# Moving the low-part subtraction of the first 64 gated-activation blocks from GpSimd to the Vector engine, with the waits that go with it

A Trainium2 kernel in raw Bass, reviewed for correctness before it was run.

## The reference

~~~python
import math
import jax, jax.numpy as jnp
from jax import lax
import numpy as np
D_MODEL = 1024
BATCH = 1
SEQ = 256
DEPTH = 2
ATTN_HEADS = 8
HEAD_DIM = 64
ATTN_WIDTH = ATTN_HEADS * HEAD_DIM
CONV_GROUPS = 8
CONV_WIDTH = D_MODEL - ATTN_WIDTH
CONV_KERNEL = 31
MIX_IN = 3 * ATTN_WIDTH + 2 * CONV_WIDTH
ROPE_THETA = 10000.0
MOBA_BLOCK = 256
MOBA_TOPK = 3
MOBA_Q_CHUNK = 32
PEER_HEADS = 8
PEER_NKEYS = 128
PEER_EXPERTS = PEER_NKEYS * PEER_NKEYS
PEER_QDIM = 256
PEER_HALF = PEER_QDIM // 2
PEER_TOPK = 16
PEER_TOK_CHUNK = 128
DEEPNORM_ALPHA = (2 * DEPTH) ** 0.25
DEEPNORM_BETA = (8 * DEPTH) ** -0.25
LN_EPS = 1e-5
kernel_name = "hymba_moba_conformer_peer_deepnorm"
def layer_norm(x, g, b):
    xf = x.astype(jnp.float32)
    mu = jnp.mean(xf, axis=-1, keepdims=True)
    xc = xf - mu
    var = jnp.mean(xc * xc, axis=-1, keepdims=True)
    y = xc * lax.rsqrt(var + LN_EPS) * g.astype(jnp.float32) + b.astype(jnp.float32)
    return y.astype(x.dtype)
def rope_tables(S):
    pos = jnp.arange(S, dtype=jnp.float32)
    inv = jnp.power(ROPE_THETA, -jnp.arange(0, HEAD_DIM, 2, dtype=jnp.float32) / HEAD_DIM)
    ang = pos[:, None] * inv[None, :]
    return jnp.cos(ang), jnp.sin(ang)
def apply_rope(t, cos, sin):
    tf = t.astype(jnp.float32)
    half = HEAD_DIM // 2
    t1, t2 = tf[..., :half], tf[..., half:]
    out = jnp.concatenate([t1 * cos - t2 * sin, t2 * cos + t1 * sin], axis=-1)
    return out.astype(t.dtype)
def split_heads(t, B, S):
    return t.reshape(B, S, ATTN_HEADS, HEAD_DIM).transpose(0, 2, 1, 3)
def moba_attention(q, k, v):
    B, H, S, Dh = q.shape
    nb = -(-S // MOBA_BLOCK)
    sp = nb * MOBA_BLOCK
    pad = ((0, 0), (0, 0), (0, sp - S), (0, 0))
    kb = jnp.pad(k, pad).reshape(B, H, nb, MOBA_BLOCK, Dh)
    vb = jnp.pad(v, pad).reshape(B, H, nb, MOBA_BLOCK, Dh)
    k_mean = jnp.mean(kb.astype(jnp.float32), axis=3)
    gate = jnp.einsum('bhsd,bhnd->bhsn', q.astype(jnp.float32), k_mean)
    q_blk = jnp.arange(S) // MOBA_BLOCK
    fully_past = jnp.arange(nb)[None, :] < q_blk[:, None]
    gate = jnp.where(fully_past, gate, -jnp.inf)
    n_sel = max(1, min(MOBA_TOPK, nb - 1))
    sel_score, sel_idx = lax.top_k(gate, n_sel)
    sel_valid = jnp.isfinite(sel_score)
    nc = S // MOBA_Q_CHUNK
    scale = HEAD_DIM ** -0.5
    b_ix = jnp.arange(B)[:, None, None, None]
    h_ix = jnp.arange(H)[None, :, None, None]
    def to_chunks(a):
        a = a.reshape(B, H, nc, MOBA_Q_CHUNK, *a.shape[3:])
        return jnp.moveaxis(a, 2, 0)
    def chunk_fn(args):
        q_c, idx_c, valid_c, start = args
        k_sel = kb[b_ix, h_ix, idx_c]
        v_sel = vb[b_ix, h_ix, idx_c]
        own = start // MOBA_BLOCK
        k_own = lax.dynamic_index_in_dim(kb, own, axis=2, keepdims=False)
        v_own = lax.dynamic_index_in_dim(vb, own, axis=2, keepdims=False)
        s_sel = jnp.einsum('bhqd,bhqrpd->bhqrp', q_c, k_sel,
                           preferred_element_type=jnp.float32) * scale
        s_sel = jnp.where(valid_c[..., None], s_sel, -jnp.inf)
        s_sel = s_sel.reshape(B, H, MOBA_Q_CHUNK, n_sel * MOBA_BLOCK)
        q_pos = start + jnp.arange(MOBA_Q_CHUNK)
        k_pos = own * MOBA_BLOCK + jnp.arange(MOBA_BLOCK)
        s_own = jnp.einsum('bhqd,bhpd->bhqp', q_c, k_own,
                           preferred_element_type=jnp.float32) * scale
        s_own = jnp.where(k_pos[None, :] <= q_pos[:, None], s_own, -jnp.inf)
        p = jax.nn.softmax(jnp.concatenate([s_sel, s_own], axis=-1), axis=-1).astype(v.dtype)
        p_sel = p[..., :n_sel * MOBA_BLOCK].reshape(B, H, MOBA_Q_CHUNK, n_sel, MOBA_BLOCK)
        p_own = p[..., n_sel * MOBA_BLOCK:]
        return (jnp.einsum('bhqrp,bhqrpd->bhqd', p_sel, v_sel)
                + jnp.einsum('bhqp,bhpd->bhqd', p_own, v_own))
    starts = jnp.arange(nc, dtype=jnp.int32) * MOBA_Q_CHUNK
    out = lax.map(chunk_fn, (to_chunks(q), to_chunks(sel_idx), to_chunks(sel_valid), starts))
    return jnp.moveaxis(out, 0, 2).reshape(B, H, S, Dh)
def conformer_conv(a, gate, w, b, g, beta):
    u = a * jax.nn.sigmoid(gate)
    u = lax.conv_general_dilated(u, w[:, None, :], window_strides=(1,),
                                 padding=[(CONV_KERNEL - 1, 0)],
                                 dimension_numbers=('NWC', 'WIO', 'NWC'),
                                 feature_group_count=CONV_WIDTH) + b
    return jax.nn.silu(layer_norm(u, g, beta))
def peer_ffn(x, w_q, sub_keys, u_tab, v_tab):
    B, S, D = x.shape
    q = (x @ w_q).reshape(B, S, PEER_HEADS, 2, PEER_HALF)
    s = jnp.einsum('bshcd,hckd->bshck', q, sub_keys, preferred_element_type=jnp.float32)
    top_s, top_i = lax.top_k(s, PEER_TOPK)
    comb = top_s[..., 0, :, None] + top_s[..., 1, None, :]
    comb = comb.reshape(B, S, PEER_HEADS, PEER_TOPK * PEER_TOPK)
    best_s, best_c = lax.top_k(comb, PEER_TOPK)
    i1 = jnp.take_along_axis(top_i[..., 0, :], best_c // PEER_TOPK, axis=-1)
    i2 = jnp.take_along_axis(top_i[..., 1, :], best_c % PEER_TOPK, axis=-1)
    expert = (i1 * PEER_NKEYS + i2).reshape(B, S, PEER_HEADS * PEER_TOPK)
    gates = jax.nn.softmax(best_s, axis=-1).reshape(B, S, PEER_HEADS * PEER_TOPK).astype(x.dtype)
    nc = S // PEER_TOK_CHUNK
    def to_chunks(a):
        a = a.reshape(B, nc, PEER_TOK_CHUNK, *a.shape[2:])
        return jnp.moveaxis(a, 1, 0)
    def chunk_fn(args):
        x_c, e_c, g_c = args
        u = u_tab[e_c]
        h = jax.nn.gelu(jnp.einsum('bcd,bced->bce', x_c, u), approximate=False)
        return jnp.einsum('bce,bced->bcd', g_c * h, v_tab[e_c])
    y = lax.map(chunk_fn, (to_chunks(x), to_chunks(expert), to_chunks(gates)))
    return jnp.moveaxis(y, 0, 1).reshape(B, S, D)
def setup_inputs(seed: int = 0) -> dict:
    key = jax.random.key(seed)
    ks = jax.random.split(key, 16)
    f32 = jnp.float32
    x = jax.random.normal(ks[0], (BATCH, SEQ, D_MODEL), f32)
    col_scale = jnp.concatenate([
        jnp.ones((2 * ATTN_WIDTH,), f32),
        jnp.full((ATTN_WIDTH,), DEEPNORM_BETA, f32),
        jnp.ones((2 * CONV_WIDTH,), f32)])
    w_in = jax.random.normal(ks[1], (DEPTH, D_MODEL, MIX_IN), f32) * D_MODEL ** -0.5 * col_scale
    conv_w = jax.random.normal(ks[2], (DEPTH, CONV_KERNEL, CONV_WIDTH), f32) * CONV_KERNEL ** -0.5
    conv_b = 0.01 * jax.random.normal(ks[3], (DEPTH, CONV_WIDTH), f32)
    conv_ln_g = 1.0 + 0.01 * jax.random.normal(ks[4], (DEPTH, CONV_WIDTH), f32)
    conv_ln_b = 0.01 * jax.random.normal(ks[5], (DEPTH, CONV_WIDTH), f32)
    w_out = jax.random.normal(ks[6], (DEPTH, D_MODEL, D_MODEL), f32) * D_MODEL ** -0.5 * DEEPNORM_BETA
    ln1_g = 1.0 + 0.01 * jax.random.normal(ks[7], (DEPTH, D_MODEL), f32)
    ln1_b = 0.01 * jax.random.normal(ks[8], (DEPTH, D_MODEL), f32)
    peer_wq = jax.random.normal(ks[9], (DEPTH, D_MODEL, PEER_HEADS * PEER_QDIM), f32) * D_MODEL ** -0.5
    peer_keys = jax.random.normal(ks[10], (DEPTH, PEER_HEADS, 2, PEER_NKEYS, PEER_HALF), f32) * PEER_HALF ** -0.5
    peer_u = jax.random.normal(ks[11], (DEPTH, PEER_EXPERTS, D_MODEL), f32) * D_MODEL ** -0.5
    peer_v = jax.random.normal(ks[12], (DEPTH, PEER_EXPERTS, D_MODEL), f32) * DEEPNORM_BETA
    ln2_g = 1.0 + 0.01 * jax.random.normal(ks[13], (DEPTH, D_MODEL), f32)
    ln2_b = 0.01 * jax.random.normal(ks[14], (DEPTH, D_MODEL), f32)
    return {"x": x, "w_in": w_in, "conv_w": conv_w, "conv_b": conv_b,
            "conv_ln_g": conv_ln_g, "conv_ln_b": conv_ln_b, "w_out": w_out,
            "ln1_g": ln1_g, "ln1_b": ln1_b, "peer_wq": peer_wq, "peer_keys": peer_keys,
            "peer_u": peer_u, "peer_v": peer_v, "ln2_g": ln2_g, "ln2_b": ln2_b}
def reference(x, w_in, conv_w, conv_b, conv_ln_g, conv_ln_b, w_out, ln1_g, ln1_b,
              peer_wq, peer_keys, peer_u, peer_v, ln2_g, ln2_b):
    B, S, _ = x.shape
    cos, sin = rope_tables(S)
    cuts = [ATTN_WIDTH, 2 * ATTN_WIDTH, 3 * ATTN_WIDTH, 3 * ATTN_WIDTH + CONV_WIDTH]
    for l in range(DEPTH):
        proj = x @ w_in[l]
        q, k, v, a, g = jnp.split(proj, cuts, axis=-1)
        q = apply_rope(split_heads(q, B, S), cos, sin)
        k = apply_rope(split_heads(k, B, S), cos, sin)
        attn = moba_attention(q, k, split_heads(v, B, S))
        attn = attn.transpose(0, 2, 1, 3).reshape(B, S, ATTN_WIDTH)
        conv = conformer_conv(a, g, conv_w[l], conv_b[l], conv_ln_g[l], conv_ln_b[l])
        mixed = jnp.concatenate([attn, conv], axis=-1) @ w_out[l]
        x = layer_norm(DEEPNORM_ALPHA * x + mixed, ln1_g[l], ln1_b[l])
        ffn = peer_ffn(x, peer_wq[l], peer_keys[l], peer_u[l], peer_v[l])
        x = layer_norm(DEEPNORM_ALPHA * x + ffn, ln2_g[l], ln2_b[l])
    return x
_drawn_inputs = setup_inputs
def setup_inputs(seed=0):
    import zlib
    import numpy as np
    out = dict(_drawn_inputs(seed))
    spreads = {}
    factors = {'conv_b': 2.841, 'conv_ln_g': 3.419, 'conv_ln_b': 3.476}
    for name, (base, spread) in spreads.items():
        noise = np.random.default_rng([zlib.crc32(name.encode()), seed]).standard_normal(out[name].shape)
        drawn = base * np.exp(spread * noise) if base else spread * noise
        out[name] = __import__('jax').numpy.asarray(drawn.astype(out[name].dtype))
    for name, factor in factors.items():
        out[name] = (out[name] * factor).astype(out[name].dtype)
    return out
~~~

## The kernel before

This version passed the check below.

Parts that the change does not touch are left out, as marked.

~~~python
from contextlib import ExitStack
import numpy as np
import concourse.bass as bass
from concourse import mybir
P = 128
SEQ, D, DEPTH = 256, 1024, 2
HEADS, DH = 8, 64
AW = HEADS * DH
CW = D - AW
TAPS = 31
PH, NK, TOPK = 8, 128, 16
HC = 2 * PH
ALPHA = (2 * DEPTH) ** 0.25
EPS = 1e-5
SCALE = DH ** -0.5
MASKED = -1e30
LOWEST = -3e38
TT = SEQ // P
KC = D // P
CT = CW // P
PAIRS = HEADS // 2
HALF = D // 2
# ... lines 23 to 28 left out
TILES = V0 + NK
RING = 4
HALF_TILES = U0 + NK - WQ0
UNITS = HALF_TILES // 2
RAW_RING, UNIT_SLOTS, UNIT_SEMS = 8, 8, 4
EARLY = 4
QP_BANKS = 3
BOUND_UNIT = 2.0 ** -26
LEAST = 2.0 ** -100
EXPONENT = 0x7F800000
LN_REACH = float(D) ** 0.5
HI_LEAD, LO_LEAD = 3, 2
WHI_LEAD, WLO_LEAD = 2, 1
GROUP = 8
GROUPS = SEQ // GROUP
GROUP_TILES = NK // 2 // GROUPS
TURN_GROUPS = RING // GROUP_TILES
TABLE_BLOCKS = 6
SHIFTS, SHIFTED = 4, 3
STRIP = P // SHIFTS
WINDOW = 288
TAP_STEPS = (2, 8, 8)
assert SHIFTS * TAP_STEPS[-1] == TAPS + 1
PE_SHARE = SHIFTS * TAP_STEPS[0]
REACH = [SHIFTS * (steps - 1) + SEQ for steps in TAP_STEPS]
assert max(REACH) + SHIFTS - 1 <= WINDOW
PER_CHUNK = TAPS + 3
TOTALS = CW // STRIP
DVE_TAPS = ((0, 0, 4, 3, 4, 4, 4, 3), (4, 6, 4, 6, 2, 0, 6, 4))
assert sum(map(sum, DVE_TAPS)) == 2 * TAPS - PE_SHARE
PROBS_RING = 4
TURNS = NK // RING
LAST = TURNS - 1
TOP_GROUPS = 4
SUM_BEHIND = 4
AT_START, AT_NORM = (20, 4), (0, 44)
AHEAD_CLOCK, AT_NORM_AHEAD = (5, 26), (0, 0)
KEEP_X = 5
CONV_BEHIND = 5
SCORE_GROUPS = HC // TOP_GROUPS
PAIR_HEADS = 2
EXP_TURN, CHOSEN_TURN = 11, 13
G_TURN = TURNS // 2
A_RESTS = ((1, 1, 1, 1), (1, 1, 1, 0)) * 4
B_RESTS = ((1, 1, 1, 1),) * 4
C_RESTS = (0, 1, 0, 1, 0, 1, 0, 1) * 2
MATCH_SUMS = 4
V_TILES = NK // 2
V_GROUPS = V_TILES // RING
V_TURN = TURNS - V_GROUPS
V_RAW_GROUPS, V_SLOTS = 3, 4
V_RAW = V_RAW_GROUPS * RING
V_AHEAD = 2
X_ADDED_AT = (5, 6)
PARTS = 2
GATE_UNIT = 2.0 ** 15
SEG = NK // 2
WIDE, NARROW = 4, 4
WIDE_SUMS = WIDE * TOPK
SUMS = WIDE_SUMS + (TOPK - WIDE) * NARROW
assert (WIDE + 1) * (NARROW + 1) > TOPK
DVE_STEPS = 431
class Signal:
    def __init__(self, ctx, nc, name, per_layer, unit=1, primed=0):
        self.sem = ctx.enter_context(nc.semaphore(name))
# ... lines 94 to 115 left out
def build(nc, x_in, stream, keys_t, conv_p, ln_p, rope, causal, x1_dram, out):
    f32, f32r, u32, bf16, f16 = (mybir.dt.float32, mybir.dt.float32r, mybir.dt.uint32,
                                 mybir.dt.bfloat16, mybir.dt.float16)
    ALU, ACT = mybir.AluOpType, mybir.ActivationFunctionType
    X = mybir.AxisListType.X
    ds = bass.ds
    ctx = ExitStack()
    with ctx:
# ... lines 124 to 248 left out
        bank = [ctx.enter_context(nc.psum_tensor(f"bank{n}", [P, 512], f32)) for n in range(8)]
# ... lines 250 to 329 left out
        act_held = ctx.enter_context(nc.semaphore("act_held"))
        pe_held = ctx.enter_context(nc.semaphore("pe_held"))
        dve_held = ctx.enter_context(nc.semaphore("dve_held"))
        pool_held = ctx.enter_context(nc.semaphore("pool_held"))
        dve_steps = ctx.enter_context(nc.semaphore("dve_steps"))
# ... lines 335 to 364 left out
        def _(sp):
# ... lines 366 to 376 left out
            for layer in range(DEPTH):
                first = layer * turns
                if layer:
                    sp.wait_ge(*tile_used(layer - 1, TILES))
                sp.dma_start(conv_sb[:, :, :], conv_p[ds(layer * P, P), :]).then_inc(*conv_in.one)
                for s in range(SHIFTS):
                    column = (CT - SHIFTED) * PER_CHUNK + s
# ... lines 384 to 414 left out
                def load_v(m):
                    n = V0 + V_TILES + m
                    if m < V_RAW:
                        sp.wait_ge(*wlo_done(layer, 8 + RING * (m + 1)))
                    else:
                        sp.wait_ge(*lo_done[n % RING](layer, (n - V_RAW) // RING + 1))
                    sp.dma_start(v_raw_of(m), stream[ds((layer * TILES + n) * P, P), :])\
                      .then_inc(*v_in[m // 2 % (V_RAW // 2)].one)
                slow = V_TILES - 2 * V_RAW
                with sp.Fori(first + V0 // RING, first + (V0 + slow) // RING) as turn:
                    for j in range(RING):
                        load(turn, turn, j)
                for m in range(slow, V_TILES):
                    turn = first + (V0 + m) // RING
                    load(turn, turn, m % RING)
                    if m % 2 == 0:
                        load_v((m - slow) // 2)
                for m in range(V_RAW, V_TILES):
                    load_v(m)
                if layer + 1 < DEPTH:
                    for j in range(RING):
                        before = V0 + V_TILES - RING + j
                        sp.wait_ge(*lo_done[j](layer, before // RING + 1))
                        sp.dma_start(raw[:, j, :], stream[ds(((layer + 1) * TILES + j) * P, P), :])\
                          .then_inc(*raw_in[j].one)
            for t in range(TT):
# ... lines 441 to 445 left out
            sp.wait_ge(*out_done(0, 2 * TT))
        @block.gpsimd
        def _(pool):
            nc.gpsimd.iota(iota[:, :], pattern=[[1, P]], base=0, channel_multiplier=0,
                           allow_small_or_imprecise_dtypes=True)
            nc.gpsimd.memset(ones[:, :], 1.0 / CW)
            nc.gpsimd.memset(tri_f[:, :], 0.0)
            nc.gpsimd.memset(ident[:, :], 0.0).then_inc(*pool_setup.one)
            pool.wait_ge(*pool_setup(0, 1))
            nc.gpsimd.affine_select(out=tri_f[:, :], in_=tri_f[:, :], compare_op=ALU.is_ge,
                                    fill=MASKED, base=0, pattern=[[-1, P]], channel_multiplier=1)
            nc.gpsimd.affine_select(out=ident[:, :], in_=ident[:, :], compare_op=ALU.not_equal,
                                    fill=1.0, base=0, pattern=[[-1, P]], channel_multiplier=1)\
              .then_inc(*consts_made.one)
            def diagonal(s):
                return ident[:, s * STRIP:(s + 1) * STRIP]
            pool.wait_ge(*consts_made(0, 1))
            nc.gpsimd.tensor_tensor(strip_sum[:, :], diagonal(0), diagonal(1), ALU.add)\
              .then_inc(*strips_summed.one)
            pool.wait_ge(*strips_summed(0, 1))
            nc.gpsimd.tensor_tensor(strip_part[:, :], strip_sum[:, :], diagonal(2), ALU.add)\
              .then_inc(*strips_summed.one)
            pool.wait_ge(*strips_summed(0, 2))
            nc.gpsimd.tensor_tensor(strip_sum[:, :], strip_part[:, :], diagonal(3), ALU.add)\
              .then_inc(*strips_summed.one)
            for layer in range(DEPTH):
                def unit_to_half(q):
                    slot = slice(q % UNIT_SLOTS, q % UNIT_SLOTS + 1)
                    pool.wait_ge(*bound_made(layer, q + 1))
                    nc.gpsimd.tensor_scalar(whole_number(to_half[:, slot]),
                                            whole_number(bound[:, slot]), -1.0, float(191 << 23),
                                            ALU.mult, ALU.add).then_inc(*unit_made.one)
                unit_to_half(0)
                pool.wait_ge(*peaks_found(layer, 2))
                nc.gpsimd.tensor_scalar(w_unit[:, 0:1], x_peak[:, 0:1], x_peak[:, 1:2], LEAST,
                                        ALU.add, ALU.max).then_inc(*w_made.one)
                nc.gpsimd.tensor_scalar(x_peak[:, 2:3], x_peak[:, 0:1], LN_REACH, x_peak[:, 1:2],
                                        ALU.mult, ALU.add).then_inc(*x_unit.one)
                pool.wait_ge(*x_unit(layer, 1))
                nc.gpsimd.tensor_scalar(x_peak[:, 3:4], x_peak[:, 2:3], LEAST, None, ALU.max)\
                  .then_inc(*x_unit.one)
                pool.wait_ge(*x_power(layer, 1))
                nc.gpsimd.tensor_scalar(whole_number(x_peak[:, 5:6]), whole_number(x_peak[:, 4:5]),
                                        -1.0, float(268 << 23), ALU.mult, ALU.add)\
                  .then_inc(*x_unit.one)
                nc.gpsimd.tensor_scalar(x_peak[:, 6:7], x_peak[:, 4:5], 2.0 ** -15, None,
                                        ALU.mult).then_inc(*x_unit.one)
                pool.wait_ge(*x_unit(layer, 4))
                nc.gpsimd.tensor_scalar(x_peak[:, 7:8], whole_number(x_peak[:, 6:7]),
                                        float(-63 << 23), None, ALU.add).then_inc(*x_unit.one)
                pool.wait_ge(*x_unit(layer, 5))
                for q in range(UNITS):
                    if q:
                        unit_to_half(q)
                    slot = slice(q % UNIT_SLOTS, q % UNIT_SLOTS + 1)
                    nc.gpsimd.tensor_scalar(whole_number(from_half[:, slot]),
                                            whole_number(bound[:, slot]), x_peak[:, 7:8], None,
                                            ALU.add).then_inc(*back_made.one)
                pool.wait_ge(*reach_made(layer, 1))
                nc.gpsimd.tensor_scalar(w_unit[:, 3:4], whole_number(w_unit[:, 1:2]), -1.0,
                                        float(309 << 23), ALU.mult, ALU.add).then_inc(*w_made.one)
                pool.wait_ge(*u_top(layer, 1))
                pool.wait_ge(*w_made(layer, 2))
                nc.gpsimd.tensor_scalar(w_unit[:, 4:5], whole_number(w_unit[:, 2:3]), -1.0,
                                        w_unit[:, 3:4], ALU.mult, ALU.add).then_inc(*w_made.one)
                pool.wait_ge(*w_made(layer, 3))
                nc.gpsimd.tensor_scalar(whole_number(w_unit[:, 5:6]), w_unit[:, 4:5],
                                        float(250 << 23), float(1 << 23), ALU.min, ALU.max)\
                  .then_inc(*w_made.one)
                pool.wait_ge(*w_made(layer, 4))
                nc.gpsimd.tensor_scalar(w_unit[:, 6:7], w_unit[:, 5:6], 1.0 / GATE_UNIT, None,
                                        ALU.mult).then_inc(*w_made.one)
                nc.gpsimd.tensor_scalar(w_unit[:, 7:8], whole_number(w_unit[:, 5:6]), -1.0,
                                        float(190 << 23), ALU.mult, ALU.add)\
                  .then_inc(*w_made.one)
                def w_rest(i, j):
                    pool.wait_ge(*whi_done(layer, RING * i + (j + 1)))
                    nc.gpsimd.tensor_tensor(
                        ws[:, j, 1, :], h[:, ds(i * (RING * SEQ) + j * SEQ, SEQ)],
                        ws[:, j, 0, :].bitcast(f32), ALU.subtract).then_inc(*wlo_done.one)
                def half_w_rest(b):
                    pool.wait_ge(*whi_done(layer, b + 1))
                    nc.gpsimd.tensor_tensor(
                        w_half[:, b % RING, 1, :], h[:, b * SEQ:(b + 1) * SEQ],
                        w_half[:, b % RING, 0, :], ALU.subtract).then_inc(*wlo_done.one)
                def v_scale(g):
                    if g == 0:
                        pool.wait_ge(*w_made(layer, 6))
                    pool.wait_ge(*v_bound_made(layer, g + 1))
                    nc.gpsimd.tensor_scalar(whole_number(v_to_half[:, v_slot(g)]),
                                            whole_number(v_bound[:, v_slot(g)]), -1.0,
                                            float(191 << 23), ALU.mult, ALU.add)\
                      .then_inc(*v_made.one)
                    nc.gpsimd.tensor_scalar(whole_number(v_back[:, v_slot(g)]),
                                            whole_number(v_bound[:, v_slot(g)]), w_unit[:, 7:8],
                                            None, ALU.add).then_inc(*v_back_made.one)
                with pool.Fori(0, V_TURN - V_AHEAD) as i:
                    for j in range(RING):
                        w_rest(i, j)
                for i in range(V_TURN - V_AHEAD, TURNS):
                    for j in range(RING):
                        if i < V_TURN:
                            w_rest(i, j)
                        else:
                            half_w_rest(RING * i + j)
                        g = i - (V_TURN - V_AHEAD) - 1
                        if j == 0 and 0 <= g < V_GROUPS:
                            v_scale(g)
        @block.scalar
        def _(act):
            act.wait_ge(*consts_made(0, 1))
            for _ in range(RING):
                act.sem_inc(gelu_done.sem, 1)
            for layer in range(DEPTH):
                def head(turn, j, following=False):
                    turn, j = turn + j // RING, j % RING
                    after = 0
                    if following:
                        after = (HALF_TILES + V_TILES) // RING
                    elif turn >= WQ0 // RING:
                        after = HALF_TILES // RING
                    act.wait_ge(*raw_in[j](layer, turn - after + 1))
                    act.wait_ge(*tile_used(layer, RING * turn + (j - RING + 1)))
                    nc.scalar.activation(hi[:, j, :], raw[:, j, :], ACT.Copy).then_inc(*hi_done.one)
                def slot_of(f):
                    return slice(f // 2 % UNIT_SLOTS, f // 2 % UNIT_SLOTS + 1)
                def half_head(f):
                    n = WQ0 + f
# ... lines 574 to 754 left out
                probs_transposed(7)
                act.dma_start(keys_sb[:, :, :], keys_t[ds(layer * P, P), :]).then_inc(*keys_in.one)
                square(0)
                pv_heads(PAIRS - 1)
# ... lines 759 to 849 left out
                def w_head(i, j):
                    i, j = i + j // RING, j % RING
                    act.wait_ge(*tile_used(layer, RING * i + (V0 + j - RING + 1)))
                    nc.scalar.activation(ws[:, j, 0, :], h[:, ds(i * (RING * SEQ) + j * SEQ, SEQ)],
                                         ACT.Copy).then_inc(*whi_done.one)
                def first_w_heads():
                    act.wait_ge(*w_done(layer, GROUPS))
                    act.wait_ge(*squared(layer, UNITS))
                    for b in range(WHI_LEAD):
                        nc.scalar.activation(ws[:, b, 0, :], h[:, b * SEQ:(b + 1) * SEQ],
                                             ACT.Copy).then_inc(*whi_done.one)
                u_turn(LAST, before_last=first_w_heads)
                def v_turn(i):
# ... lines 863 to 871 left out
                def half_w_head(b):
                    act.wait_ge(*tile_used(layer, V0 + b - RING + 1))
                    nc.scalar.activation(w_half[:, b % RING, 0, :], h[:, b * SEQ:(b + 1) * SEQ],
                                         ACT.Copy).then_inc(*whi_done.one)
                def v_square(g, pair):
                    k = 2 * g + pair
# ... lines 878 to 913 left out
                for t in range(TT):
                    act.dma_start(x[:, t, :], x1_dram[t * P:(t + 1) * P, :]).then_inc(*x1_back.one)
                act.wait_ge(*wlo_done(layer, SEG))
                act.wait_ge(*g_ps(layer, 2 * GROUPS))
                act.dma_start(ln2_g[:, :], ln_p[ds(layer * 4 + 2, 1), :].to_broadcast([P, D]))\
# ... lines 919 to 932 left out
        def _(dve):
# ... lines 934 to 946 left out
            for layer in range(DEPTH):
                step = Steps(dve, dve_steps, layer * DVE_STEPS, DVE_STEPS)
                def rest(turn, j):
                    turn, j = turn + j // RING, j % RING
                    dve.wait_ge(*hi_done(layer, RING * turn + (j + 1)))
                    vec.tensor_tensor(lo[:, j, :], raw[:, j, :], hi[:, j, :].bitcast(f32),
                                      ALU.subtract).then_inc(*lo_done[j].one)
                def bound_of(q):
                    dve.wait_ge(*summed_ps(layer, q + 1))
# ... lines 956 to 973 left out
                def half_v_rest(m):
                    n, g, slot = v_place(m)
                    dve.wait_ge(*hi_done(layer, n + 1))
                    vec.scalar_tensor_tensor(half_w[:, slot, 1, :], v_raw_of(m),
                                             v_to_half[:, v_slot(g)], half_w[:, slot, 0, :],
                                             ALU.mult, ALU.subtract).then_inc(*lo_done[slot].one)
                def v_bound_of(g):
                    dve.wait_ge(*v_summed(layer, g + 1))
# ... lines 982 to 988 left out
                def v_sums_out(g, t):
                    done = 2 * TT * (g + 1)
                    if t == 0:
                        dve.wait_ge(*tile_used(layer, V0 + V_TILES + RING * (g + 1)))
                        if g < 0:
                            dve.wait_ge(*wlo_done(layer, SEG))
                        else:
                            dve.wait_ge(*v_back_made(layer, g + 1))
# ... lines 997 to 1017 left out
                def x_rests(done):
                    for t, c in ((0, 0), (0, 1), (1, 0), (1, 1)):
# ... lines 1020 to 1026 left out
                        else:
                            here = xt[:, 4 * c:4 * c + 4, :, t * P:(t + 1) * P]
                            vec.tensor_tensor(here[:, :, 1, :], src, here[:, :, 0, :].bitcast(f32),
                                              ALU.subtract).then_inc(*xt_lo.one)
                def layer_norm(which, gain, shift, last):
                    halves = [slice(c * HALF, (c + 1) * HALF) for c in range(2)]
# ... lines 1033 to 1294 left out
                for i in range(PH // PAIR_HEADS):
                    for e in range(PAIR_HEADS):
                        g0 = 2 * (PAIR_HEADS * i + e)
                        sums = comb[:, TT * e:TT * e + TT, :]
                        for cols, a0, n_a, n_b in ((slice(0, WIDE_SUMS), 0, WIDE, TOPK),
                                                   (slice(WIDE_SUMS, SUMS), WIDE, TOPK - WIDE,
                                                    NARROW)):
                            first = top_v[:, :, g0, a0:a0 + n_a]
# ... lines 1303 to 1314 left out
                vec.tensor_tensor(gate[:, :, :, :].rearrange("p t g k -> p (t g) k"),
                                  best_v[:, :, :, :].rearrange("p t g k -> p (t g) k"),
                                  best_v[:, :, :, 0:1].rearrange("p t g k -> p (t g) k")
                                  .to_broadcast([P, TT * PH, TOPK]),
                                  ALU.subtract).then_inc(*best_done.one)
                def whole(t):
                    return t[:, :, :, :]
# ... lines 1322 to 1339 left out
                step(vec.tensor_copy(whole(narrow_f), whole(narrow_u)))
                step(vec.tensor_tensor(whole(place_f), whole(place_f), whole(row_f), ALU.subtract))
                more_rests(1)
                step.settle()
                step(vec.tensor_tensor(whole(narrow_f), whole(narrow_f), whole(col_f),
                                       ALU.subtract))
                step(vec.tensor_tensor(whole(place_f), whole(place_f), whole(is_narrow), ALU.mult))
                step.settle()
# ... lines 1348 to 1350 left out
                    return places[:, :, h, :]
                def by_head(t):
                    return t[:, :, :, :].rearrange("p t e k -> p (t e) k")
                step(vec.tensor_tensor(place_of(0), by_head(row_f), by_head(place_f), ALU.add))
                step.settle()
                step(vec.tensor_tensor(place_of(1), by_head(col_f), by_head(narrow_f), ALU.add))
                step.settle_alone(dve_held)
                keys_of = top_i[:, :, :, :].rearrange("p t g k -> p (t g) k")
                for a in range(TOPK):
                    step(vec.scalar_tensor_tensor(
                        matched[:, a].rearrange("p g h k -> p (g h) k"),
                        places[:, :, :, :].rearrange("p g h k -> p (g h) k"), float(a),
                        keys_of[:, :, a:a + 1].to_broadcast([P, TT * HC, TOPK]),
                        ALU.is_equal, ALU.mult))
                    more_rests(C_RESTS[a])
                def add_matches(into, of):
                    step.settle()
                    step(vec.tensor_tensor(matched[:, into:into + MATCH_SUMS],
                                           matched[:, into:into + MATCH_SUMS],
                                           matched[:, of:of + MATCH_SUMS], ALU.add))
                add_matches(0, MATCH_SUMS)
                add_matches(2 * MATCH_SUMS, 3 * MATCH_SUMS)
                more_rests(1)
                step.settle()
                for h in range(2):
                    step(vec.tensor_tensor(
                        key_sums[:, :, h].rearrange("p a t (e k) -> p a (t e) k", k=TOPK),
                        matched[:, 0:MATCH_SUMS, :, h, :],
                        matched[:, 2 * MATCH_SUMS:3 * MATCH_SUMS, :, h, :], ALU.add))
                more_rests(1)
                dve.wait_ge(*gate_exp(layer, 1))
                step(vec.tensor_reduce(gate_sum[:, :, :].rearrange("p t g -> p (t g)"),
                                       gate[:, :, :, :].rearrange("p t g k -> p (t g) k"), X,
                                       ALU.add))
                step.settle()
                step(vec.reciprocal(gate_inv[:, :, :], gate_sum[:, :, :]))
                step.settle()
                vec.tensor_tensor(gate[:, :, :, :].rearrange("p t g k -> p (t g) k"),
                                  gate[:, :, :, :].rearrange("p t g k -> p (t g) k"),
                                  gate_inv[:, :, :].rearrange("p t g -> p (t g)")[:, :, None]
                                  .to_broadcast([P, TT * PH, TOPK]), ALU.mult)\
                   .then_inc(*chosen.one)
                chosen_at = U0 + RING * CHOSEN_TURN
                assert made[0] <= chosen_at + LO_LEAD, made[0] - U0
                more_rests(chosen_at + LO_LEAD - made[0])
                dve.wait_ge(*x1_kept(layer, TT))
                for t in range(TT):
                    tok = slice(t * P, (t + 1) * P)
                    dve.wait_ge(*chosen_ps(layer, t + 1))
                    for n in range(3):
                        src = bank[t][:, min(n, 1) * P:(min(n, 1) + 1) * P]
                        step(vec.tensor_copy(i_t[:, tok, n, :],
                                             src[:, :, None].to_broadcast([P, P, 2])))
# ... lines 1404 to 1409 left out
                    vec.scalar_tensor_tensor(gate_part[:, groups, 1, :, :], twice, GATE_UNIT,
                                             gate_part[:, groups, 0, :, :], ALU.mult,
                                             ALU.subtract).then_inc(*tables.one)
                    more_rests(RING // TT)
                    if t + 1 < TT:
# ... lines 1415 to 1419 left out
                pairs = [P, PARTS, GROUP, SEG // 2, 2]
                def one_hots(seg, i, k, slot=0):
                    one_hot = gate_slots[seg][slot][0]
                    tok = ds(i * (TURN_GROUPS * GROUP) + k * GROUP, GROUP)
                    shape = [P, GROUP, 3, SEG // 2, 2]
                    vec.tensor_tensor(
                        one_hot[:, :, :].rearrange("p t (n k e) -> p t n k e", n=3, e=2),
                        key_block[:, 2 * seg:2 * seg + 3].rearrange("p n (k e) -> p n k e", e=2)
                        [:, None, :, :, :].to_broadcast(shape),
                        i_t[:, tok][:, :, :, None, :].to_broadcast(shape),
                        ALU.is_equal).then_inc(*hot_done.one)
                def gated(seg, i, k, slot=0):
                    one_hot, gated_a = gate_slots[seg][slot]
                    dve.wait_ge(*hot_done(layer, seg * GROUPS + TURN_GROUPS * i + (k + 1)))
                    vec.tensor_tensor(
                        gated_a[:, :, :, :].rearrange("p n t (k e) -> p n t k e", e=2),
                        one_hot[:, :, 0:SEG].rearrange("p t (k e) -> p t k e", e=2)
                        [:, None, :, :, :].to_broadcast(pairs),
                        gate_part[:, ds(i * TURN_GROUPS + k, 1)]
                        .rearrange("p g n t e -> p (g n) t e")
                        [:, :, :, None, :].to_broadcast(pairs),
                        ALU.mult).then_inc(*gated_done.one)
                def gate_block(seg, i, k):
                    dve.wait_ge(*g_ps(layer, seg * GROUPS + TURN_GROUPS * i + (k + 1)))
                    here = h_blocks[:, seg * SEG:(seg + 1) * SEG,
                                    ds(i * (TURN_GROUPS * GROUP) + k * GROUP, GROUP)]
                    src = (acc_banks, ring_banks)[seg][k % 2][:, :]
                    scale = w_unit[:, 6:7] if seg else 1.0 / GATE_UNIT
                    vec.scalar_tensor_tensor(here, src.rearrange("p (t b) -> p b t", b=SEG),
                                             scale, here, ALU.mult, ALU.mult)\
                       .then_inc(*w_done.one)
                def rest_beside(seg, i, tile, unrolled=False):
                    if seg == 0:
                        u_rest(i + G_TURN, tile)
                    elif unrolled and RING * i + tile + LO_LEAD >= V_TILES:
                        half_v_rest(RING * i + tile + LO_LEAD - V_TILES)
                    else:
                        rest(i + V0 // RING, tile + LO_LEAD)
                    if unrolled and tile == 2:
                        v_bound_of(i - (V_TURN - V_AHEAD))
                def turn_by_group(seg, i, following, next_made=False):
                    for k in range(TURN_GROUPS):
                        gate_block(seg, i, k)
                        afters = [(seg, i, k + 1)] if k + 1 < TURN_GROUPS else following
                        for slot, after in enumerate(afters):
                            if not (next_made and k == 0):
                                one_hots(*after, slot)
                        for j in range(GROUP_TILES):
                            rest_beside(seg, i, GROUP_TILES * k + j)
                            if j == 0:
                                for slot, after in enumerate(afters):
                                    gated(*after, slot)
                def turn_by_pair(seg, i, following, unrolled=False):
                    for k in range(TURN_GROUPS):
                        gate_block(seg, i, k)
                        after = following[k]
                        if after:
                            one_hots(*after, k)
                        for j in range(GROUP_TILES):
                            rest_beside(seg, i, GROUP_TILES * k + j, unrolled)
                            if after and j == 0:
                                gated(*after, k)
                for i in range(CHOSEN_TURN + 1, G_TURN):
                    for j in range(RING):
                        u_rest(i, j)
                        if i == G_TURN - 1 and j < 2:
                            one_hots(0, 0, j, j)
                            gated(0, 0, j, j)
                dve.wait_ge(*gelu_done(layer, SEG))
                dve.sem_inc(dve_held, 1)
                for i in range(G_TURN - 2):
                    turn_by_pair(0, i, ((0, i + 1, 0), (0, i + 1, 1)))
                turn_by_pair(0, G_TURN - 2, ((0, G_TURN - 1, 0), None))
                turn_by_group(0, G_TURN - 1, [(1, 0, 0)])
                dve.wait_ge(*w_made(layer, 6))
                dve.wait_ge(*g_ps(layer, GROUPS + 1))
                one_hots(1, 0, 1)
                dve.wait_ge(*gelu_done(layer, NK))
                dve.sem_inc(dve_held, 1)
                turn_by_group(1, 0, [(1, 1, 0)], next_made=True)
                dve.wait_ge(*wlo_done(layer, TABLE_BLOCKS))
                turn_by_group(1, 1, [(1, 2, 0), (1, 2, 1)])
                with dve.Fori(2, V_TURN - V_AHEAD) as i:
                    turn_by_pair(1, i, ((1, i + 1, 0), (1, i + 1, 1)))
                i = V_TURN - V_AHEAD
                turn_by_pair(1, i, ((1, i + 1, 0), (1, i + 1, 1)), True)
                turn_by_pair(1, G_TURN - 1, (None, None), True)
                for g in range(V_GROUPS):
                    for j in range(RING):
                        m = RING * g + j + LO_LEAD
                        if m < V_TILES:
                            half_v_rest(m)
                        if j < TT:
                            v_sums_out(g - 1, j)
                        if j == 2 and g + V_AHEAD < V_GROUPS:
                            v_bound_of(g + V_AHEAD)
                        if j == 3 and g in X_ADDED_AT:
                            add_x(X_ADDED_AT.index(g), 2 * TT * (g + 1))
                dve.wait_ge(*x_added(layer, TT))
                dve.wait_ge(*v_out(layer, 2 * TT * V_GROUPS))
                dve.wait_ge(*v_back_made(layer, V_GROUPS))
                dve.wait_ge(*ln2_in(layer, 2))
                layer_norm(1, ln2_g, ln2_b, x_ready)
                assert step.n == DVE_STEPS, step.n
        @block.tensor
        def _(pe):
# ... lines 1526 to 1531 left out
            for layer in range(DEPTH):
# ... lines 1533 to 1548 left out
                def first_half_weight(part, slot, k):
                    tile = half_parts(WQ0 if slot == WQ0 % RING else WQ0 + 1)
                    return tile[:, part, k * P:(k + 1) * P]
                def unit_sum(first, turn=0):
                    pe.wait_ge(*squared(layer, 2 * turn + (first + 1)))
# ... lines 1554 to 1558 left out
                def tile_by_x(slot, dst, weight=weight, xt=xt, between=None):
                    for k in range(KC):
                        if between and k == SUM_BEHIND:
                            between()
                        mm(dst, weight(0, slot, k), xt[:, k, 0, :], start=k == 0, stop=False)
# ... lines 1564 to 1569 left out
                def first_by_x(n0, dsts, done, ready, clock_products, weight=weight, xt=xt,
                               between=None):
                    tiles = list(enumerate(dsts, n0))
                    def high_by_high(t, c, tokens, follows=False):
                        pe.wait_ge(*xt_hi(layer, done + 2 * t + c + 1))
                        for n, dst in tiles:
                            if c == 0:
                                pe.wait_ge(*hi_done(layer, n + 1))
                            for k in range(4 * c, 4 * c + 4):
                                mm(dst[:, tokens], weight(0, n % RING, k), xt[:, k, 0, tokens],
                                   start=k == 0 and not follows, stop=False)
                    def low_by_high(n, dst, final):
                        pe.wait_ge(*lo_done[n % RING](layer, n // RING + 1))
                        for k in range(KC):
                            last = mm(dst, weight(1, n % RING, k), xt[:, k, 0, :], start=False,
                                      stop=final and k == KC - 1)
                        return last
                    for t in range(TT):
                        keep_clock(clock_products[t])
                        for c in range(2):
                            transpose_x(ready(t, c), t, c)
                        if between and t == 0:
                            between()
                            for c in range(2):
# ... lines 1594 to 1836 left out
                def u_tile(i, j, sums=(0, 2)):
                    u_ready(i, j)
                    pe.wait_ge(*gelu_done(layer, RING * i + (j - RING + 1)))
                    half_tile(j, ring_banks[j][:, 0:SEQ],
                              (lambda: unit_sum((U0 - WQ0 + j + 4) // 2, i)) if j in sums else None)
                def gate_matrices(seg, i, k, slot=0):
                    one_hot, gated_a = gate_slots[seg][slot]
                    pe.wait_ge(*gated_done(layer, seg * GROUPS + TURN_GROUPS * i + (k + 1)))
                    pe.wait_ge(*w_done(layer, seg * GROUPS + TURN_GROUPS * i + (k - 1)))
                    for t in range(GROUP):
                        dst = (acc_banks, ring_banks)[seg][k % 2][:, t * SEG:(t + 1) * SEG]
# ... lines 1848 to 1896 left out
                def v_ready(i, j):
                    pe.wait_ge(*lo_done[j](layer, i + (V0 // RING + 1)))
                    pe.wait_ge(*wlo_done(layer, RING * i + (j + 1)))
                def v_sum_of(g):
                    pe.wait_ge(*v_squared(layer, 2 * g + 2))
# ... lines 1902 to 1942 left out
def kernel(x, w_in, conv_w, conv_b, conv_ln_g, conv_ln_b, w_out, ln1_g, ln1_b,
# ... lines 1944 to 1947 left out
    L = DEPTH
# ... lines 1949 to 1966 left out
    args = [nc.dram_tensor(f"in_{name}", a.shape, mybir.dt.float32, kind="ExternalInput").ap()
            for name, a in arrays.items()]
    result = nc.dram_tensor("result", (SEQ, D), mybir.dt.float32, kind="ExternalOutput").ap()
    x1_dram = nc.dram_tensor("x1_kept", (SEQ, D), mybir.dt.float32, kind="Internal").ap()
# ... lines 1971 to 1974 left out
~~~

## The change

The low half of each f32r split of the gated activations, `ws[:, j, 1, :] = h - ws[:, j, 0, :]`, is made on the Vector engine for the first 64 V blocks, beside the weight remainders and one block ahead of the PE. GpSimd keeps the half-precision blocks 64 to 127 and the V scales, and starts its blocks once the Vector engine has counted its 64. The wait that frees the first six blocks of `h` for the second one-hot slot moves to where the Vector engine's own count has passed six. A loop variable is renamed so that `h` still means the tensor inside the Vector engine's function.

~~~diff
--- before.py
+++ after.py
@@ -517,14 +517,11 @@
                                         ALU.mult).then_inc(*w_made.one)
                 nc.gpsimd.tensor_scalar(w_unit[:, 7:8], whole_number(w_unit[:, 5:6]), -1.0,
                                         float(190 << 23), ALU.mult, ALU.add)\
                   .then_inc(*w_made.one)
-                def w_rest(i, j):
-                    pool.wait_ge(*whi_done(layer, RING * i + (j + 1)))
-                    nc.gpsimd.tensor_tensor(
-                        ws[:, j, 1, :], h[:, ds(i * (RING * SEQ) + j * SEQ, SEQ)],
-                        ws[:, j, 0, :].bitcast(f32), ALU.subtract).then_inc(*wlo_done.one)
                 def half_w_rest(b):
+                    if b == V_TILES:
+                        pool.wait_ge(*wlo_done(layer, V_TILES))
                     pool.wait_ge(*whi_done(layer, b + 1))
                     nc.gpsimd.tensor_tensor(
                         w_half[:, b % RING, 1, :], h[:, b * SEQ:(b + 1) * SEQ],
                         w_half[:, b % RING, 0, :], ALU.subtract).then_inc(*wlo_done.one)
@@ -538,16 +535,11 @@
                       .then_inc(*v_made.one)
                     nc.gpsimd.tensor_scalar(whole_number(v_back[:, v_slot(g)]),
                                             whole_number(v_bound[:, v_slot(g)]), w_unit[:, 7:8],
                                             None, ALU.add).then_inc(*v_back_made.one)
-                with pool.Fori(0, V_TURN - V_AHEAD) as i:
-                    for j in range(RING):
-                        w_rest(i, j)
                 for i in range(V_TURN - V_AHEAD, TURNS):
                     for j in range(RING):
-                        if i < V_TURN:
-                            w_rest(i, j)
-                        else:
+                        if i >= V_TURN:
                             half_w_rest(RING * i + j)
                         g = i - (V_TURN - V_AHEAD) - 1
                         if j == 0 and 0 <= g < V_GROUPS:
                             v_scale(g)
@@ -1371,13 +1363,13 @@
                 add_matches(0, MATCH_SUMS)
                 add_matches(2 * MATCH_SUMS, 3 * MATCH_SUMS)
                 more_rests(1)
                 step.settle()
-                for h in range(2):
+                for side in range(2):
                     step(vec.tensor_tensor(
-                        key_sums[:, :, h].rearrange("p a t (e k) -> p a (t e) k", k=TOPK),
-                        matched[:, 0:MATCH_SUMS, :, h, :],
-                        matched[:, 2 * MATCH_SUMS:3 * MATCH_SUMS, :, h, :], ALU.add))
+                        key_sums[:, :, side].rearrange("p a t (e k) -> p a (t e) k", k=TOPK),
+                        matched[:, 0:MATCH_SUMS, :, side, :],
+                        matched[:, 2 * MATCH_SUMS:3 * MATCH_SUMS, :, side, :], ALU.add))
                 more_rests(1)
                 dve.wait_ge(*gate_exp(layer, 1))
                 step(vec.tensor_reduce(gate_sum[:, :, :].rearrange("p t g -> p (t g)"),
                                        gate[:, :, :, :].rearrange("p t g k -> p (t g) k"), X,
@@ -1447,9 +1439,17 @@
                     scale = w_unit[:, 6:7] if seg else 1.0 / GATE_UNIT
                     vec.scalar_tensor_tensor(here, src.rearrange("p (t b) -> p b t", b=SEG),
                                              scale, here, ALU.mult, ALU.mult)\
                        .then_inc(*w_done.one)
+                def w_rest(i, j):
+                    i, j = i + j // RING, j % RING
+                    dve.wait_ge(*whi_done(layer, RING * i + (j + 1)))
+                    vec.tensor_tensor(
+                        ws[:, j, 1, :], h[:, ds(i * (RING * SEQ) + j * SEQ, SEQ)],
+                        ws[:, j, 0, :].bitcast(f32), ALU.subtract).then_inc(*wlo_done.one)
                 def rest_beside(seg, i, tile, unrolled=False):
+                    if seg and not (unrolled and RING * i + tile + WLO_LEAD >= V_TILES):
+                        w_rest(i, tile + WLO_LEAD)
                     if seg == 0:
                         u_rest(i + G_TURN, tile)
                     elif unrolled and RING * i + tile + LO_LEAD >= V_TILES:
                         half_v_rest(RING * i + tile + LO_LEAD - V_TILES)
@@ -1459,8 +1459,10 @@
                         v_bound_of(i - (V_TURN - V_AHEAD))
                 def turn_by_group(seg, i, following, next_made=False):
                     for k in range(TURN_GROUPS):
                         gate_block(seg, i, k)
+                        if (seg, i, k) == (1, 1, 1):
+                            dve.wait_ge(*wlo_done(layer, TABLE_BLOCKS))
                         afters = [(seg, i, k + 1)] if k + 1 < TURN_GROUPS else following
                         for slot, after in enumerate(afters):
                             if not (next_made and k == 0):
                                 one_hots(*after, slot)
@@ -1490,15 +1492,15 @@
                 for i in range(G_TURN - 2):
                     turn_by_pair(0, i, ((0, i + 1, 0), (0, i + 1, 1)))
                 turn_by_pair(0, G_TURN - 2, ((0, G_TURN - 1, 0), None))
                 turn_by_group(0, G_TURN - 1, [(1, 0, 0)])
+                w_rest(0, 0)
                 dve.wait_ge(*w_made(layer, 6))
                 dve.wait_ge(*g_ps(layer, GROUPS + 1))
                 one_hots(1, 0, 1)
                 dve.wait_ge(*gelu_done(layer, NK))
                 dve.sem_inc(dve_held, 1)
                 turn_by_group(1, 0, [(1, 1, 0)], next_made=True)
-                dve.wait_ge(*wlo_done(layer, TABLE_BLOCKS))
                 turn_by_group(1, 1, [(1, 2, 0), (1, 2, 1)])
                 with dve.Fori(2, V_TURN - V_AHEAD) as i:
                     turn_by_pair(1, i, ((1, i + 1, 0), (1, i + 1, 1)))
                 i = V_TURN - V_AHEAD
~~~

## The check

The check is the build for the chip, then a run in the instruction-level simulator with its race detector on. The run must end, and the outputs must be finite and agree with the reference within bounds. The ways it can end:

A. it passes
B. a data race: two accesses to the same memory (SBUF, PSUM or DRAM) that nothing orders, a PSUM bank conflict among them
C. a semaphore race: a wait that different increments can meet, or an increment or clear that is not ordered with a wait and can change what the wait sees
D. deadlock or hang: instructions wait on each other for ever, whether the build finds the cycle, the simulator stops, or the run times out
E. NaN or inf turns up in an output or on the way
F. wrong values: finite, but they differ from the reference by more than the check allows
G. a read of memory that was never written or still holds another tile's data, or an access out of bounds
H. the build refuses the kernel: no space, an operand or instruction that the hardware rules do not allow, or a check of the builder such as low-precision accumulation
I. the chip stops the program with an error

## The review, before the run

**Count of `wlo_done`.** The Vector engine issues `w_rest(0, 0)` and then `w_rest(i, tile + WLO_LEAD)` in `rest_beside` for `seg == 1`.
- Turn 0 gives blocks 1–4, turn 1 gives 5–8, `dve.Fori(2, 14)` gives 9–56, turn 14 gives 57–60 and turn 15 gives 61–63.
- In turn 15, tile 3 would be block 64, and the `unrolled` test drops it.
- That is 64 in all. Pool adds `half_w_rest(64..127)`, so the layer still totals 128.

**Two incrementing engines.** Pool's first increment follows `pool.wait_ge(*wlo_done(layer, V_TILES))`, so counts 1–64 are the Vector engine's and 65–128 are Pool's. In layer 1, the Vector engine's first increment waits on `whi_done`. That depends on the new `x`, hence on the PE's last V tile, whose `v_ready` waited for count 128. The increments are totally ordered.

**Self-waits on the Vector engine.** `TABLE_BLOCKS` is 6. At the old place, before turn 1, only five rests (0–4) would have been issued, and the wait would hang. At `(1, 1, 1)` blocks 0–6 have been issued, so it is met. Slot 1 of segment 1 is first written just after, by `one_hots(1, 2, 1, 1)`; slot 0 was already in use without this wait. `wlo_done(layer, SEG)` in `v_sums_out(-1, 0)` comes after all 64.

**`ws` reuse.** `w_rest(n)` waits for `whi_done(n + 1)`. ACT's `w_head` waited for `tile_used` through V tile n−4, so the PE has left the slot. Blocks 0 and 1 go through `first_w_heads`, which waits for `w_done(layer, GROUPS)`. This also orders the Vector engine's read of `h` after its own `gate_block` writes. It is safe.

**`h` reuse by DMA.** `load_v(m)` waits for `8 + RING * (m + 1)`, at most 56, and all of these are Vector engine counts. `load_v(k)` needs Vector tile 10+4k, while the next V tile load is needed at tile 39+2k. For k ≤ 11 there is no cycle.

**Pool.** `v_scale(0)` no longer trails block 60, but it still waits for `v_bound_made`, and the Vector engine issues that at tile 58. Slot reuse across layers is ordered by the same signal. `half_w_rest` still waits for `whi_done`.

**Deadlock, the doubtful part.** The Vector engine at tile n now waits for the head of block n+1. With `WHI_LEAD` 2, ACT issues it at step n−1, the same step as the weight head that `rest` already needed (`HI_LEAD` 3 against `LO_LEAD` 2). That adds no new ACT dependency.

On the PE side the slack shrinks by one tile. `w_rest(2q+1)` follows `gate_block(q)`, so the PE must issue `gate_matrices` for group q before V tile 2q+1, where 2q+2 was enough before. `v_bound_of(0)` at tile 58 likewise requires `v_sum_of(0)` before V tile 60, where 61 was enough. The PE's V loop is not shown.

The Vector engine waits for `g_ps(layer, GROUPS + 1)` before `gelu_done(layer, NK)`. This suggests that the matrices for group q come at about tile 2q−1, which leaves room. This hidden PE order deserves the least trust.

**Start.** `w_rest(0, 0)` needs `first_w_heads`, which comes before ACT's last gelu and needs segment 0's 32 gate blocks. All of those, and the U remainders, precede it on the Vector engine. Nothing loops back.

**Names and build.** `for h in range(2)` would have made `h` a local integer; it is renamed `side`. Another bare `h` loop in the hidden part of that function would break the build. Operands, the f32r output and the dynamic `ds` follow `rest` and `gate_block`. `step.n` is not touched.

**Numerics.** It is the same fp32 subtraction with the same output type. The Vector engine already makes the weight remainders this way.

A 0.80, B 0.04, C 0.03, D 0.07, E 0.01, F 0.01, G 0.01, H 0.02, I 0.01

Forecast: A

## The result

The version passed the check. It also gave the right result on a Trainium2 chip.

## An earlier try

An earlier version of this change deadlocked:

~~~text
DeadlockException: Deadlock detected!
simulate(): machine quiescent with 32 timeline(s) still parked — deadlock:
  core 0 I-12375: parked on DeviceAcquire { device: Engine { engine: PE, component: WAIT_STAGE }, role: OTHER, parts: DeviceParts { mask: 65535, mode: 0 } }
  core 0 I-12375: parked on SemWait { wait: SyncWait { sync_type: semaphore, id: 219, ant_name: Some("w_lo_done"), wait_mode: sem_ge_imm, wait_value: Some(6), wait_reg: None }, receive_overhead_ns: 29 }
  core 0 I-12376: parked on DeviceAcquire { device: Engine { engine: PE, component: WAIT_STAGE }, role: OTHER, parts: DeviceParts { mask: 65535, mode: 0 } }
  core 0 I-12377: parked on DeviceAcquire { device: Engine { engine: PE, component: WAIT_STAGE }, role: OTHER, parts: DeviceParts { mask: 65535, mode: 0 } }
  core 0 I-12378: parked on DeviceAcquire { device: Engine { engine: PE, component: WAIT_STAGE }, role: OTHER, parts: DeviceParts { mask: 65535, mode: 0 } }
  core 0 I-12379: parked on DeviceAcquire { device: Engine { engine: PE, component: WAIT_STAGE }, role: OTHER, parts: DeviceParts { mask: 65535, mode: 0 } }
[cut]
~~~

From that version to this one:

~~~diff
--- before.py
+++ after.py
@@ -1454,18 +1454,20 @@
                     elif unrolled and RING * i + tile + LO_LEAD >= V_TILES:
                         half_v_rest(RING * i + tile + LO_LEAD - V_TILES)
                     else:
                         rest(i + V0 // RING, tile + LO_LEAD)
                     if unrolled and tile == 2:
                         v_bound_of(i - (V_TURN - V_AHEAD))
                 def turn_by_group(seg, i, following, next_made=False):
                     for k in range(TURN_GROUPS):
                         gate_block(seg, i, k)
+                        if (seg, i, k) == (1, 1, 1):
+                            dve.wait_ge(*wlo_done(layer, TABLE_BLOCKS))
                         afters = [(seg, i, k + 1)] if k + 1 < TURN_GROUPS else following
                         for slot, after in enumerate(afters):
                             if not (next_made and k == 0):
                                 one_hots(*after, slot)
                         for j in range(GROUP_TILES):
                             rest_beside(seg, i, GROUP_TILES * k + j)
                             if j == 0:
                                 for slot, after in enumerate(afters):
                                     gated(*after, slot)
@@ -1492,19 +1494,18 @@
                 turn_by_pair(0, G_TURN - 2, ((0, G_TURN - 1, 0), None))
                 turn_by_group(0, G_TURN - 1, [(1, 0, 0)])
                 w_rest(0, 0)
                 dve.wait_ge(*w_made(layer, 6))
                 dve.wait_ge(*g_ps(layer, GROUPS + 1))
                 one_hots(1, 0, 1)
                 dve.wait_ge(*gelu_done(layer, NK))
                 dve.sem_inc(dve_held, 1)
                 turn_by_group(1, 0, [(1, 1, 0)], next_made=True)
-                dve.wait_ge(*wlo_done(layer, TABLE_BLOCKS))
                 turn_by_group(1, 1, [(1, 2, 0), (1, 2, 1)])
                 with dve.Fori(2, V_TURN - V_AHEAD) as i:
                     turn_by_pair(1, i, ((1, i + 1, 0), (1, i + 1, 1)))
                 i = V_TURN - V_AHEAD
                 turn_by_pair(1, i, ((1, i + 1, 0), (1, i + 1, 1)), True)
                 turn_by_pair(1, G_TURN - 1, (None, None), True)
                 for g in range(V_GROUPS):
                     for j in range(RING):
                         m = RING * g + j + LO_LEAD
~~~

## Which parts matter

Each of these was run through the same check:

- the change without its part at lines 521 to 527 (from `def w_rest(i, j):`) of the kernel before: failed with a semaphore race ("SemaphoreRace: Pool (I-1596) increments semaphore 219:w_lo_done from 64 to 65 and is not ordered after PE (I-12725)'s wait for it >= 64, which can be met by DVE (I-7728) (incremented it to 64) and also by this update: on hardware the wait may pass after either.")
- the change without its part at lines 1463 to 1463 (from `afters = [(seg, i, k + 1)] if k + 1 < TURN_GROUPS else following`) of the kernel before: passed the check

## Why

**Two engines, one counter.** `wlo_done` is now incremented by the Vector engine for blocks 0–63 and by GpSimd for blocks 64–127. The new line `pool.wait_ge(*wlo_done(layer, V_TILES))` holds GpSimd's first increment until the Vector engine's 64 are in, so every value up to 64 belongs to the Vector engine.

The run without the part at lines 521 to 527 lacked that wait. It failed with "SemaphoreRace: Pool (I-1596) increments semaphore 219:w_lo_done from 64 to 65 and is not ordered after PE (I-12725)'s wait for it >= 64". The hazard shows in the code. GpSimd's block 64 needs the ACT head of block 64, and the only wait inside `half_w_head` is `tile_used(layer, V0 + b - RING + 1)`, which for block 64 asks for V tiles 0–60. By the printed waits GpSimd could therefore count while the Vector engine still owed some of blocks 61–63. The PE's `v_ready` could then pass with a low part unwritten. The wait on `whi_done` alone does not prevent this.

**The count itself.** One block comes from `w_rest(0, 0)`. Turn i adds 4i+1 to 4i+4, and turn 15 loses its last, since 4·15 + 3 + `WLO_LEAD` = 64 fails the test in `rest_beside`. That makes 64, and GpSimd's 64 more make 128. Without that test the Vector engine would also try block 64 (not run).

**The Vector engine waiting on itself.** In the earlier try, its code order was:
- `w_rest(0, 0)`, then `turn_by_group(1, 0, ...)` with blocks 1–4, which is five increments;
- the wait for `TABLE_BLOCKS`, which is 6;
- `turn_by_group(1, 1, ...)`, whose first tile makes block 5, the sixth increment.

The waiter stood before the only instruction that could release it, on the same engine. The printed lines show the PE parked on `w_lo_done` at 6, which is what `v_ready(1, 1)` asks for (4 + 2). The Vector engine's own line is not among those printed, but moving this wait is the whole difference between that version and the passing one. At `(1, 1, 1)` blocks 0–6 have been issued, so 6 is always reached.

**Whether that wait is still needed.** The run without it passed the check. Before the change GpSimd read those blocks of `h` and the Vector engine wrote the next one-hots over them, so the order had to come across engines. Now the Vector engine makes these reads itself, and before it writes slot 1 its `gate_block(1, 1, 1)` waits for `g_ps`, which the PE increments for that group only after `v_ready(1, 1)` has waited for `wlo_done` at 6. That `TABLE_BLOCKS` protects a second one-hot slot laid over `h` is inferred; the allocation is left out above.

**`h` and `ws`.** `w_rest` reads what the Vector engine's own segment-0 `gate_block` wrote. The order runs through ACT: `act.wait_ge(*w_done(layer, GROUPS))`, then `whi_done`, then the wait in `w_rest`. From block 2 on, ACT's `w_head` refills a `ws` slot after its `tile_used` wait; blocks 0 and 1 go through `first_w_heads`, which waits for `w_done` and `squared` instead. `w_rest` follows the head in each case.

**The name `h`.** With the old `for h in range(2)`, `h` inside `w_rest` would be the loop's integer, and the subscript would fail while the kernel is built (not run).

**Not settled.** The PE's V loop is left out, so its room for the Vector engine's earlier dependence is shown by the runs that passed, not by the printed code. Whether the change saves time is not shown.

## On a chip

This version also gave the right result on a Trainium2 chip. The version without the moved `TABLE_BLOCKS` wait has only a simulator pass.

## The review in hindsight

The forecast was right. Two of its steps are borne out by the other runs. The review counted 64 Vector engine increments and tied GpSimd's first one to `pool.wait_ge(*wlo_done(layer, V_TILES))`, concluding that "counts 1–64 are the Vector engine's and 65–128 are Pool's". The run without that wait failed, so the change depends on that line. It also worked out that at the old place "only five rests (0–4) would have been issued, and the wait would hang", which agrees with the earlier try.

One gap is real. The review showed that the moved wait is met but did not ask whether it is still needed. The PE waits for `wlo_done` at 6 in `v_ready(1, 1)` before it makes the gate matrices that `gate_block(1, 1, 1)` waits for, so the order was already there without the moved wait. The run without it passed.

The least trust went to the PE order, which is left out above; the passing run found no deadlock there.

## What to carry to other kernels

When work moves from one engine to another, list every wait on its counter. A wait that used to be cross-engine may now sit on the incrementing engine, so count the increments issued before it in that engine's own order: one short, with no other engine to supply it, is a hang. When two engines share a counter, make the second wait for the first's full count, because waits on its input data alone need not order the increments, and check that the first engine's next round of increments comes after the second's last. Then ask of each old wait whether it still protects anything, since the move may have made it redundant. Off the PE, program order on one engine is not by itself a reason to drop a wait, because on the chip it does not make a read-after-write safe.
